# A change to a kernel

A Trainium2 kernel in raw Bass. Each change is traced through the code before it is run; then its result is given, and at the end why.

## The inputs

From the reference program:

~~~python
D_MODEL = 1024
BATCH = 1
SEQ = 1024
DEPTH = 1
DEC_BATCH = 8
DEC_SEQ = 1
PAST_LEN = 512
PAGE_SIZE = 128
N_HEADS = 8
HEAD_DIM = 64
D_ATTN = N_HEADS * 2 * HEAD_DIM
POOL_WINDOWS = (2, 4, 8, 16)
N_POOL_GROUPS = len(POOL_WINDOWS)
D_POOL = D_MODEL // 2
POOL_GROUP = D_POOL // N_POOL_GROUPS
POOL_BUF = max(POOL_WINDOWS) - 1
D_FF = 4 * D_MODEL
ROPE_THETA = 10000.0
Q_BLOCK = 128
RMS_EPS = 1e-6
SUBLN_EPS = 1e-5
NEG_INF = -1e30
OFF_Q = D_POOL
OFF_K = OFF_Q + D_ATTN
OFF_V = OFF_K + D_ATTN
OFF_G = OFF_V + D_ATTN
D_IN = OFF_G + 2 * D_MODEL
kernel_name = 'hybrid_pool_diffattn_decode_step'
_drawn_inputs = setup_inputs
def setup_inputs(seed: int = 0) -> dict:
    key = jax.random.key(seed)
    ks = jax.random.split(key, 24)
    f32 = jnp.float32
    def nrm(k, shape, scale):
        return jax.random.normal(k, shape, f32) * scale
    n_pages = PAST_LEN // PAGE_SIZE
    n_pool_pages = (DEC_BATCH * n_pages * 5) // 4
    page_table = jax.random.permutation(ks[5], n_pool_pages)[:DEC_BATCH * n_pages]
    page_table = page_table.reshape(DEC_BATCH, n_pages).astype(jnp.int32)
    return {
        'x_prompt': nrm(ks[0], (BATCH, SEQ, D_MODEL), 1.0),
        'x_sample': nrm(ks[1], (DEC_BATCH, DEC_SEQ, D_MODEL), 1.0),
        'state_pool': nrm(ks[2], (DEPTH, DEC_BATCH, POOL_BUF, D_POOL), 1.0),
        'cache_k': nrm(ks[3], (DEPTH, n_pool_pages, PAGE_SIZE, N_HEADS, 2 * HEAD_DIM), 1.0),
        'cache_v': nrm(ks[4], (DEPTH, n_pool_pages, PAGE_SIZE, N_HEADS, 2 * HEAD_DIM), 1.0),
        'page_table': page_table,
        'g_mix': 1.0 + nrm(ks[6], (DEPTH, D_MODEL), 0.05),
        'w_in': nrm(ks[7], (DEPTH, D_MODEL, D_IN), D_MODEL ** -0.5),
        'w_pool_grp': nrm(ks[8], (DEPTH, N_POOL_GROUPS, POOL_GROUP, POOL_GROUP), POOL_GROUP ** -0.5),
        'pool_scale': 1.0 + nrm(ks[9], (DEPTH, D_POOL), 0.1),
        'w_pool_proj': nrm(ks[10], (DEPTH, D_POOL, D_MODEL), D_POOL ** -0.5),
        'lambda_q1': nrm(ks[11], (DEPTH, HEAD_DIM), 0.1),
        'lambda_k1': nrm(ks[12], (DEPTH, HEAD_DIM), 0.1),
        'lambda_q2': nrm(ks[13], (DEPTH, HEAD_DIM), 0.1),
        'lambda_k2': nrm(ks[14], (DEPTH, HEAD_DIM), 0.1),
        'g_subln': 1.0 + nrm(ks[15], (DEPTH, 2 * HEAD_DIM), 0.05),
        'w_attn_proj': nrm(ks[16], (DEPTH, D_ATTN, D_MODEL), D_ATTN ** -0.5),
        'w_o': nrm(ks[17], (DEPTH, D_MODEL, D_MODEL), D_MODEL ** -0.5),
        'g_mlp': 1.0 + nrm(ks[18], (DEPTH, D_MODEL), 0.05),
        'w_up': nrm(ks[19], (DEPTH, D_MODEL, D_FF), D_MODEL ** -0.5),
        'w_down': nrm(ks[20], (DEPTH, D_FF, D_MODEL), D_FF ** -0.5),
        'g_final': 1.0 + nrm(ks[21], (D_MODEL,), 0.05),
    }
def setup_inputs(seed=0):
    import zlib
    import numpy as np
    out = dict(_drawn_inputs(seed))
    spreads = {}
    factors = {'lambda_k2': 3.796, 'g_subln': 2.8}
    for name, (base, spread) in spreads.items():
        noise = np.random.default_rng([zlib.crc32(name.encode()), seed]).standard_normal(out[name].shape)
        drawn = base * np.exp(spread * noise) if base else spread * noise
        out[name] = __import__('jax').numpy.asarray(drawn.astype(out[name].dtype))
    for name, factor in factors.items():
        out[name] = (out[name] * factor).astype(out[name].dtype)
    return out
~~~

## The kernel

This version passes the check below. Parts that the changes do not touch are left out, as marked.

~~~python
from contextlib import ExitStack
import concourse.bass as bass
from concourse import mybir
ALU = mybir.AluOpType
ACT = mybir.ActivationFunctionType
AX_X = mybir.AxisListType.X
F32 = mybir.dt.float32
F32R = mybir.dt.float32r
BF16 = mybir.dt.bfloat16
P = 128
D = 1024
KT = D // P
SEQ = 1024
DEC = 8
TOK = SEQ + DEC
NTT = SEQ // P
NCH = 3
CH = TOK // NCH
HEADS = 8
HD = 64
# ... lines 21 to 23 left out
NG = 4
D_POOL = NG * P
WINDOWS = (2, 4, 8, 16)
BUF = 15
PAD = BUF + 1
PAGES = 4
# ... lines 30 to 35 left out
RMS_EPS = 1e-6
# ... lines 37 to 39 left out
W_QKV = 4 * HEADS
RAW_QKV = 16 * HEADS
PART_A = [("u", 0), ("u", 1), ("gate", 6), ("grp", 0), ("u", 2), ("gate", 7), ("grp", 1), ("u", 3), ("grp", 2),
# ... lines 43 to 50 stand in the diff
S_ATTN = len(PART_A)
S_OUT = S_ATTN + KT
FG = 8
KH = KT // 2
NH = TOK // 2
CW = NH // 2
# ... lines 57 to 65 left out
def decoder_layer(nc, ins, outs):
# ... lines 67 to 78 left out
    def put(name, shape, dtype, at=None):
        size = 1
        for n in shape[1:]:
            size *= n
        size *= 2 if dtype == BF16 else 4
        off = cursor[0] if at is None else at
        t = nc.alloc_sbuf_tensor_at(name, shape, dtype, offset=off)
        end = (off + size + 31) // 32 * 32
        if at is None:
            cursor[0] = end
        return t, end
# ... lines 90 to 92 left out
    stat, _ = put("stat", [P, 64], F32)
# ... lines 94 to 96 left out
    ones, _ = put("ones", [P, P], F32)
    pages, _ = put("pages", [1, DEC * PAGES], mybir.dt.int32)
    base_h = cursor[0]
    h_hi, _ = put("h_hi", [P, KT, TOK], F32R)
    h_lo, _ = put("h_lo", [P, KT, TOK], F32R)
    w_raw, _ = put("w_raw", [P, 3, KT, P], F32)
    w_hi, _ = put("w_hi", [P, 3, KT, P], F32R)
    w_lo, _ = put("w_lo", [P, 3, KT, P], F32R)
# ... lines 105 to 140 left out
    full = KT * TOK * 4
    r2, r3, r4, tmp = base, base + full, base + 2 * full, base + 3 * full
    slot2 = [t for t in (base - 3 * 3 * KT * P * 4 + i * 3 * KT * P * 4 + 2 * KT * P * 4 for i in range(3))]
    kv_slots, _ = put("kv_pages", [P, 2, HEADS // 2 * TOK], F32, r2)
    kv_pg = kv_slots[:, :, 0:PAGES * D].rearrange("p s (g d) -> p s g d", g=PAGES)
    o_raw, _ = put("o_raw", [P, HEADS, TOK], F32, r2)
# ... lines 147 to 156 stand in the diff
    gx, _ = put("gx", [P, KT, TOK], F32, r3)
    ff_lo, a = put("ff_lo", [P, KH, TOK], F32R, r3)
    ff_hi, _ = put("ff_hi", [P, KH, TOK], F32R, a)
    ff_raw, _ = put("ff_raw", [P, KH, TOK], F32, r3)
    y_hi, a = put("y_hi", [P, NG, TOK], F32R, r4)
    y_lo, a = put("y_lo", [P, NG, TOK], F32R, a)
    smp_q, _ = put("smp_q", [P, D], F32, tmp)
    smp_k, _ = put("smp_k", [P, D], F32, r4 - 4 * D)
# ... lines 165 to 172 left out
    gate, t0 = put("gate", [P, TOK], F32, tmp)
# ... lines 174 to 178 left out
    us, a = put("us", [P, NG, DEC, 16], F32, a)
# ... lines 180 to 203 left out
    sq_sum, _ = put("sq_sum", [P, TOK], F32, tmp)
    diag, a = put("diag", [P, NTT + 1, P], F32, a)
    assert a <= nc.sbuf_usable_end
    r_bc, _ = put("r_bc", [P, TOK], F32, tmp)
    def combo(name, places):
        parts = []
        for i, at in enumerate(places):
# ... lines 211 to 230 left out
    for i, at in enumerate((ring_at, w0 + 6 * KT * P * 4, w0 + 5 * KT * P * 4)):
# ... lines 232 to 248 left out
    with ExitStack() as ctx:
        ps = ctx.enter_context(nc.psum_tensor("ps", [P, 8, 512], F32))
# ... lines 251 to 254 left out
        def sem(name):
            return ctx.enter_context(nc.semaphore(name))
# ... lines 257 to 263 left out
        s_whi, s_wlo = sem("w_hi_ready"), sem("w_lo_ready")
        s_z, s_zfree, s_qk = sem("z_ready"), sem("z_free"), sem("qk_rotated")
# ... lines 266 to 269 left out
        s_s, s_mx, s_nb, s_exp = sem("scores_ready"), sem("max_ready"), sem("bias_ready"), sem("exp_ready")
# ... lines 271 to 274 left out
        s_ont, s_one, s_ot = sem("onT_ready"), sem("onT_out"), sem("oT_stored")
        s_kv = [sem(f"kv_stored{i}") for i in range(2)]
        s_ones, s_tile, s_free = sem("ones_ready"), sem("product_ready"), [sem(f"product_out{i}") for i in range(2)]
# ... lines 278 to 282 left out
        s_pad, s_ust, s_us = sem("pad_ready"), sem("stateT_ready"), sem("stateT_out")
        s_osd, s_diag, s_rbc = sem("os_diag"), sem("diag_ready"), sem("r_bc_ready")
# ... lines 285 to 288 left out
        s_win, s_pooled, s_plhi, s_pllo, s_yhi = [sem(n) for n in ("window", "pooled", "pl_hi", "pl_lo", "y_hi")]
        s_tail, s_tailc, s_wghi, s_wglo = [sem(n) for n in ("tailT", "tail_out", "wg_hi", "wg_lo")]
        s_own, s_vt, s_vtc = sem("own_steps"), sem("vT_ready"), sem("vT_out")
        s_prod, s_kred, s_sct, s_soft, s_sexp = [sem(n) for n in ("k_products", "k_sums", "scoresT", "soft_steps",
                                                                  "sample_exp")]
# ... lines 294 to 299 stand in the diff
        s_gx, s_csum, s_chi, s_clo, s_mgf = [sem(n) for n in ("gained_x1", "combination_sums", "combinations_hi",
                                                              "combinations_lo", "merged_half_read")]
# ... lines 302 to 309 left out
        def rows(t):
            return P if t < NTT else DEC
        def toks(t):
            return slice(t * P, t * P + rows(t))
# ... lines 314 to 327 left out
        VS = 2
        def weighing(b, slot, g, n=PAGES // 2):
# ... lines 330 to 336 stand in the diff
            return ap.rearrange("p (c n) -> p c n", c=NCH)
        def part_a():
            l = 0
            for s_, (kind, n) in enumerate(PART_A):
                yield s_, kind, n, (s_ // 2, s_ % 2, l // 2, l % 2)
# ... lines 342 to 344 left out
        at = {(kind, n): t for s_, kind, n, t in part_a()}
# ... lines 346 to 371 left out
        def weight_sums(k):
            g, i = divmod(k, GROUP)
            if i >= 2 * W_BLOCKS:
                return 4 * 2 * (g + 1)
            p, i = divmod(i, W_BLOCKS)
            return 4 * (2 * g + p) + min(i, 4)
        def acc_a(p):
            return ps[:, 6:8, 0:CW] if p == 0 else ps[:, 0:2, 0:CW]
        acc_b, acc_c = ps[:, 4:6, 0:CW], ps[:, 2:4, 0:CW]
        def two(ap):
            return ap.rearrange("p (c n) -> p c n", c=2)
        def ff_place(q, c):
            return 2 * (q % 2) + c % 2, HALVES[1 - c // 2]
        def tile_done(eng, t):
            eng.wait_ge(s_tile, 2 * t[0] + t[1] + 1)
        def tile_out(eng, t):
            eng.wait_ge(s_free[t[1]], t[0] + 1)
        @block.sync
        def _(sp):
# ... lines 391 to 466 left out
            def load_keys(b):
                need(sp, s_kred, b - 1)
                load_pages(b, b % 2, cache_k, 0, PAGES, s_pg)
                sp.dma_start(q_bc[b % 2][:], q_scr[b:b + 1].to_broadcast([P, D])).then_inc(s_pg[b % 2], 16)
# ... lines 471 to 474 left out
            sp.wait_ge(s_wlo, W_QKV)
# ... lines 476 to 479 left out
            sp.dma_start(state[0:DEC * BUF], state_pool[0].rearrange("b r c -> (b r) c")).then_inc(s_state, 16)
            store_kv(HEADS - 1, 1)
# ... lines 482 to 494 stand in the diff
            load_keys(1)
            def store_tail():
                sp.wait_ge(s_tailc, 1)
                sp.dma_start(new_pool_p[0, 0], tail_st[0:BUF]).then_inc(s_out, 16)
                sp.dma_start(new_pool_s[0, :, BUF - 1], tail_st[BUF:BUF + DEC]).then_inc(s_out, 16)
# ... lines 500 to 566 left out
        def _(pe):
# ... lines 568 to 629 left out
            def weight_transposes(h, i, r, proj):
# ... lines 631 to 642 left out
                for k in blocks:
                    mm = pe.transpose(bank_t[r][:, (k - 4 * r) * P:(k - 4 * r + 1) * P],
                                      prob[:, i % 2, 0, k * P:(k + 1) * P], ident[:])
                mm.then_inc(s_at, 1)
            def values(h, par, i):
# ... lines 648 to 650 left out
                for k in range(i + 1):
                    for m, a in enumerate((aT_hi, aT_lo)):
                        mm = pe.matmul(bank_o[:, 0:2 * P], a[:, k * P:(k + 1) * P],
# ... lines 654 to 656 left out
            def out_transposes(h, par, r, banks):
                if r == 0:
                    pe.wait_ge(s_on, h + 1)
                for t in range(4 * r, 4 * r + 4):
                    mm = pe.transpose(banks[r][:, (t - 4 * r) * P:(t - 4 * r + 1) * P],
                                      o_st[:, par, t], ident[:])
                mm.then_inc(s_ont, 1)
            def product(t, a_hi, a_lo, kts, ready=None, r0=1, between=None, part=None, half_read=None,
                        read=None):
                sh, sp, lh, lp = t
                first, behind = part or (0, kts)
                if first == 0:
                    pe.wait_ge(s_wlo, W_QKV + 2 * lh + lp + 1)
                    need(pe, s_free[sp], sh)
                for kt in range(first, behind):
                    if ready is not None:
                        pe.wait_ge(ready, kt + r0)
                    mm = passes(sp, w_hi[:, lp, kt], w_lo[:, lp, kt], a_hi[:, kt], a_lo[:, kt], kt == 0, kt == kts - 1)
                    if half_read is not None and kt == kts // 2 - 1:
                        mm.then_inc(half_read, 1)
                    if read is not None and kt < kts - 1:
                        mm.then_inc(read, 1)
                    if between and kt in between:
                        between[kt]()
            def passes(sp, wh, wl, ah, al, first, last):
                for m, (w, a) in enumerate(((wh, ah), (wh, al), (wl, ah))):
                    for c in range(NCH):
                        mm = pe.matmul(ps[:, SET[sp] + c, 0:CH], w, a[:, c * CH:(c + 1) * CH],
                                       start=(first and m == 0), stop=(last and m == 2))
                if last:
                    mm.then_inc(s_tile, 1)
                return mm
            def head(h, par, proj, normed):
                def turn_qk(t):
                    if t == 0:
                        need(pe, s_atlo, 12 * h)
                    elif t >= 4:
                        pe.wait_ge(s_atlo, 12 * h + ROUNDS[t] + 2)
                    else:
                        pe.wait_ge(s_qklo, 8 * (h + 1) + t)
                    if t == 2 and normed:
# ... lines 698 to 703 stand in the diff
                            pe.wait_ge(s_qklo, NTT)
                            pe.wait_ge(s_zfree, NTT + 1)
                    elif not proj:
# ... lines 707 to 749 left out
                head(2 * p + 1, 1, True, True)
                head(2 * p + 2, 0, True, True)
# ... lines 752 to 758 stand in the diff
            def last_head_out():
                out_transposes(last, 1, 0, (ps[:, 6], ps[:, 7]))
                out_transposes(last, 1, 1, (ps[:, 6], ps[:, 7]))
            def state_transposes():
                pe.wait_ge(s_state, 16)
                pe.wait_ge(s_one, 2 * HEADS)
                n = DEC * BUF
                for g in range(NG):
                    mm = pe.transpose(ps[:, 6, g * n:(g + 1) * n], state[0:n, g * P:(g + 1) * P], ident[0:n, 0:n])
                mm.then_inc(s_ust, 1)
            def own_transposes():
                pe.wait_ge(s_smp, 48)
                pe.wait_ge(s_us, 1)
# ... lines 772 to 778 left out
            def tail_transpose(g):
                tile_out(pe, at["u", g])
                n = BUF + DEC
                pe.transpose(bank_o[0:n, g * P:(g + 1) * P], up[:, PAD + TOK - n:PAD + TOK], ident[:]).then_inc(s_tail, 1)
            def score_transposes():
                pe.wait_ge(s_kred, DEC)
                pe.wait_ge(s_vtc, 1)
                for g in range(PAGES):
                    mm = pe.transpose(ps[:, 6, g * P:(g + 1) * P], sc_all[:, g], ident[:])
# ... lines 788 to 795 left out
            def cached_values(b):
                pe.wait_ge(s_vout, 2)
                pe.wait_ge(s_vs, VS * (b + 1))
                for h in range(HEADS):
                    mm = pe.matmul(ps[:, 6, b * HEADS + h:b * HEADS + h + 1], kv_pg[:, b % 2, 0, h * P:(h + 1) * P],
                                   ones[:, 0:1], start=True, stop=True)
                mm.then_inc(s_v, 1)
# ... lines 803 to 805 left out
            def sample_norms():
                pe.wait_ge(s_osq, 3)
                pe.matmul(bank_o[0:n_bh, 0:1], o_s[:, 2], ones[:, 0:1], start=True, stop=True).then_inc(s_oss, 1)
            def spread_norms():
                pe.wait_ge(s_osd, 1)
                pe.matmul(bank_o[:, 64:64 + n_bh], ones[0:n_bh], o_s[0:n_bh, 3], start=True, stop=True).then_inc(s_oss, 1)
                pe.wait_ge(s_xs, 16)
                for k in range(KT):
                    mm = pe.transpose(ps[:, 6, k * DEC:(k + 1) * DEC], x_smp[0:DEC, k * P:(k + 1) * P],
                                      ident[0:DEC, 0:DEC])
# ... lines 816 to 827 stand in the diff
                            read=s_hread if (kind, n) == ("ga", KT - 1) else None)
                    if kind == "u":
                        tail_transpose(n - 1)
                elif kind == "grp":
                    if n == NG - 1:
                        tail_transpose(n)
# ... lines 834 to 852 left out
            for m in range(0, KT // 2):
                for par in range(2):
                    pe.wait_ge(s_xin[par], 16 * m + 16)
                    pe.wait_ge(s_xc, 2 * m + par + 1)
                    for k in range(NTT):
                        mm = pe.transpose(ps[:, 6 + k // 4, k % 4 * P:(k % 4 + 1) * P], x_nat[par][:, k], ident[:])
                    mm.then_inc(s_xt, 1)
                    product(out_tile(m, par), mg_hi, mg_lo, KT, s_mglo, half_read=s_mgf if 2 * m + par == KT - 1 else None)
            def token_sums():
                pe.wait_ge(s_sqs, KT + 1)
                pe.wait_ge(s_xc, KT + 1)
                for t in range(NTT + 1):
                    mm = pe.matmul(ps[0:rows(t), 0, t:t + 1], sq_sum[:, toks(t)], ones[:, 0:1], start=True, stop=True)
                mm.then_inc(s_n2, 1)
            def spread_factors():
                pe.wait_ge(s_diag, 1)
                for t in range(NTT):
                    mm = pe.matmul(ps[:, t // 4, t % 4 * P:(t % 4 + 1) * P], ones[:], diag[:, t], start=True, stop=True)
                mm.then_inc(s_n2, 1)
            def spread_sample_factors():
                pe.wait_ge(s_rbc, 1)
                pe.matmul(ps[:, 0, 0:DEC], ones[0:DEC], diag[0:DEC, NTT, 0:DEC], start=True, stop=True).then_inc(s_n2, 1)
            def half_product(k, acc, combination, opens, ready=(), between=None):
                pe.wait_ge(s_mlo, k + 1)
                wh, wl = ring[k % 3]
                kts = KH // len(combination)
                for kt in range(KH):
# ... lines 880 to 882 left out
                    for m, (w, a) in enumerate(((wh, th), (wh, tl), (wl, th))):
                        for c in range(2):
                            mm = pe.matmul(acc[:, c], w[:, kt], a[:, kt % kts, c * CW:(c + 1) * CW],
# ... lines 886 to 889 left out
                mm.then_inc(s_blk, 1)
            def up_pair(g, p):
                q, k = 2 * g + p, up_block(g, p, 0)
                first = q == 0
# ... lines 894 to 925 left out
            def down(g):
                q = 2 * g + 1
                for n in range(KT):
# ... lines 929 to 937 left out
                    for kt in range(KH):
                        if n == 0 and kt != 1:
                            pe.wait_ge(s_flo, 4 * q + (0, 0, 3, 4)[kt])
                        for m, (w, a) in enumerate(((wh, ff_hi), (wh, ff_lo), (wl, ff_hi))):
                            for c in range(NCH):
                                mm = pe.matmul(ps[:, SET[n % 2] + c, 0:CH], w[:, kt], a[:, kt, c * CH:(c + 1) * CH],
# ... lines 944 to 957 left out
        def _(act):
            def split_qkv(hn, quarters):
                for j in range(3):
                    act.wait_ge(s_raw[j], 16 * hn + 16)
                for q in quarters:
# ... lines 963 to 966 left out
                    part = slice(2 * q, 2 * q + 2)
# ... lines 968 to 1002 left out
            def o_out(h, par, i):
                act.wait_ge(s_o, 8 * h + i + 1)
                need(act, s_oe, 8 * h + i)
                act.activation(o_low[:], bank_o[:, P:2 * P], ACT.Copy, scale=rsum[:, i, 0:1]).then_inc(s_ol, 1)
# ... lines 1007 to 1010 left out
            def on_out(h, r, banks=bank_t[::-1]):
# ... lines 1012 to 1014 left out
                act.activation(oT_st[:, 512 * r:512 * r + 512], banks[r][:, 0:512], ACT.Copy,
                               scale=cols[:, 1:2]).then_inc(s_one, 1)
                if r == 1:
                    act.wait_ge(s_one, 2 * h + 2)
                    act.dma_start(oT_scr[bass.ds(h, 1)].rearrange("a e n -> e (a n)"), oT_st[:]).then_inc(s_ot, 16)
            def head(h, par, proj, normed):
# ... lines 1021 to 1029 stand in the diff
                        o_out(h - 1, 1 - par, NTT - 1)
                    if s >= 1:
# ... lines 1032 to 1054 left out
            for t in range(NTT + 4):
# ... lines 1056 to 1063 left out
                if t == NTT:
                    act.wait_ge(s_const, N_CONST)
                    act.wait_ge(s_lam_sum, 1)
                    act.activation(stat[:, 34:36], stat[:, 32:34], ACT.Exp).then_inc(s_lam_exp, 1)
# ... lines 1068 to 1072 left out
            def high(l):
                act.wait_ge(s_raw[l], RAW_QKV + 16)
                act.wait_ge(s_z, (NTT + 1) * HEADS)
                act.activation(w_hi[:, l], w_raw[:, l], ACT.Copy).then_inc(s_whi, 1)
            def next_high(t):
                sh, sp, lh, lp = t
                act.wait_ge(s_raw[lp], RAW_QKV + 16 * (lh + 2))
                tile_done(act, t)
                act.activation(w_hi[:, lp], w_raw[:, lp], ACT.Copy).then_inc(s_whi, 1)
# ... lines 1082 to 1096 stand in the diff
            def weigh_half(b):
                act.wait_ge(s_vlate[b % 2], 8 * PAGES * (b // 2 + 1))
                for g in range(PAGES // 2, PAGES):
                    for h in range(HEADS):
                        part = kv_pg[:, b % 2, g, h * P:(h + 1) * P]
                        done = act.activation(part, part, ACT.Copy, scale=a_all[:, g, b * HEADS + h:b * HEADS + h + 1])
                done.then_inc(s_vp, 1)
            def attention_high():
                act.wait_ge(s_osmp, 1)
                act.wait_ge(s_xt, 1)
                act.activation(xsT.rearrange("p k b -> p (k b)"), ps[:, 6, 0:64], ACT.Copy).then_inc(s_xc, 1)
                for h in range(HEADS):
# ... lines 1109 to 1111 left out
                    else:
                        tile_done(act, at["ga", KT - 1])
                    act.activation(o_hi[:, h], o_raw[:, h], ACT.Copy).then_inc(s_ohi, 1)
# ... lines 1115 to 1131 stand in the diff
                    if n < NG - 1:
                        pooled_high(n + 1)
                    else:
                        act.wait_ge(s_tail, NG)
                        act.activation(tail_st[0:BUF + DEC], bank_o[0:BUF + DEC, 0:D_POOL], ACT.Copy).then_inc(s_tailc, 1)
                elif kind == "gate":
# ... lines 1138 to 1188 left out
            for n in range(KT):
# ... lines 1190 to 1208 left out
                act.activation(gx[:, n], x1[:, n], ACT.Copy, scale=g_mlp_c[:, n:n + 1]).then_inc(s_gx, 1)
                if n < KH:
                    act.wait_ge(s_gx, n + 1)
                    act.activation(c_b11[0][0][:, n], gx[:, n, HALVES[0]], ACT.Copy).then_inc(s_chi, 1)
# ... lines 1213 to 1216 left out
                if n < KH:
                    act.wait_ge(s_csum, n + 1)
                    act.activation(c_t1[0][0][:, n], gx[:, n, HALVES[0]], ACT.Copy).then_inc(s_chi, 1)
                elif n == KT - 2:
                    block_high(1)
                elif n == KT - 1:
                    combination_high(c_t2[1], gx[:, 2:4, HALVES[0]], s_csum, 12)
            def copy_factors():
                act.wait_ge(s_n2, 2)
                act.activation(r_bc[:, 0:SEQ].rearrange("p (b n) -> p b n", b=2), ps[:, 0:2], ACT.Copy).then_inc(s_rbc, 1)
                act.wait_ge(s_n2, 3)
                act.activation(r_bc[:, SEQ:TOK], ps[:, 0, 0:DEC], ACT.Copy).then_inc(s_rbc, 1)
            def partial_out(q, i):
                block, acc = ((0, acc_a(q % 2)), (1, acc_b), (2, acc_a(q % 2)))[i]
                act.wait_ge(s_blk, up_block(q // 2, q % 2, block) + 1)
                if q:
                    act.wait_ge(s_ev, 3 * (q - 1) + (3, 2, 1)[i])
                elif i == 2:
                    act.wait_ge(s_sqs, KT + 1)
                act.activation(two(parts[i]), acc, ACT.Copy).then_inc(s_part, 1)
# ... lines 1237 to 1298 left out
        def _(dve):
# ... lines 1300 to 1383 left out
            def head(h, par, proj, normed, k_par):
                if proj:
                    split_qkv(h + 1, (2, 3) if normed else (0, 1, 2, 3))
                for s in range(NTT + 1):
# ... lines 1388 to 1394 left out
                    elif s == 0 and normed:
                        o_sum(h - 1, 1 - par, NTT - 1)
                    if s >= 1:
                        weight_low(h, s - 1, 0)
                    if s >= 5:
# ... lines 1400 to 1405 stand in the diff
                        rotate(h + 1, 1 - par, s, k_par)
                    if proj and s >= 1:
                        qk_low(h + 1, 1 - par, s - 1)
            def lambda_steps():
# ... lines 1410 to 1414 left out
                dve.tensor_reduce(stat[:, 32:34], lam_pr[:], AX_X, ALU.add).then_inc(s_lam_sum, 1)
            def lambda_ready():
                dve.wait_ge(s_lam_exp, 1)
                dve.tensor_tensor(stat[:, 36:37], stat[:, 35:36], stat[:, 34:35], ALU.subtract).then_inc(s_lam1, 1)
                dve.wait_ge(s_lam1, 1)
                dve.tensor_scalar(nlam[:], stat[:, 36:37], -LAM_INIT, None, ALU.add).then_inc(s_lam, 1)
# ... lines 1421 to 1427 left out
            for t in range(NTT + 5):
# ... lines 1429 to 1438 left out
                if t == NTT + 3:
                    dve.wait_ge(s_hlo, 2 * (NTT + 1))
                    h_rows = h_smp.rearrange("p k (j b) -> p k j b", b=DEC)
                    dve.tensor_copy(h_smp[:, :, 0:DEC], h_hi[:, :, SEQ:TOK]).then_inc(s_hs, 1)
# ... lines 1443 to 1455 left out
            def low(l):
                dve.wait_ge(s_whi, W_QKV + l + 1)
                dve.tensor_tensor(w_lo[:, l], w_raw[:, l], w_hi[:, l].bitcast(F32), ALU.subtract).then_inc(s_wlo, 1)
            def next_low(t):
# ... lines 1460 to 1471 stand in the diff
                src, reach = up, 1
                if g:
                    dve.wait_ge(s_pllo, g)
                for k in range(g + 1):
# ... lines 1476 to 1479 left out
                    dve.tensor_tensor(dst_[:, lo_:PAD + SEQ], src[:, lo_:PAD + SEQ], src[:, lo_ - reach:PAD + SEQ - reach],
                                      ALU.add).then_inc(s_win, 1)
                    src, reach = dst_, 2 * reach
                dve.tensor_copy(us[:, g, :, BUF], up[:, PAD + SEQ:PAD + TOK]).then_inc(s_ufx, 1)
                dve.wait_ge(s_win, done + g + 1)
                dve.tensor_tensor(ufix[:, 0:w - 1], src[:, PAD:PAD + w - 1], inv_n[:, 0:w - 1], ALU.mult)
# ... lines 1486 to 1491 stand in the diff
                dve.wait_ge(s_ufx, 2 * g + 2)
                dve.scalar_tensor_tensor(pooled[:, SEQ:TOK], ufix[:, 16:16 + DEC], 1.0 / w, us[:, g, :, BUF], ALU.mult,
                                         ALU.subtract)
                dve.tensor_tensor(pooled[:, 0:w - 1], ufix[:, 0:w - 1], up[:, PAD:PAD + w - 1],
                                  ALU.subtract).then_inc(s_pooled, 1)
            def pooled_low(g):
                dve.wait_ge(s_plhi, g + 1)
                dve.tensor_tensor(pl_lo[:], pooled[:], pl_hi[:].bitcast(F32), ALU.subtract).then_inc(s_pllo, 1)
            def own_scores():
# ... lines 1501 to 1504 left out
                dve.tensor_reduce(own_s[0:DEC], smp_q[0:DEC].rearrange("p (m e) -> p m e", e=HD), AX_X,
                                  ALU.add).then_inc(s_own, 1)
# ... lines 1507 to 1550 left out
            def sample_outputs():
# ... lines 1552 to 1557 left out
                dve.tensor_tensor(o_s[:, 0], ps[:, 6, 0:64], o_s[:, 1], ALU.add).then_inc(s_osq, 1)
                dve.wait_ge(s_osq, 2)
                dve.tensor_tensor(o_s[:, 2], o_s[:, 0], o_s[:, 0], ALU.mult).then_inc(s_osq, 1)
            def sample_scales():
                dve.wait_ge(s_oss, 1)
                n_bh = DEC * HEADS
                dve.tensor_scalar(dst[0:n_bh, 16:17], bank_o[0:n_bh, 0:1], 1.0 / DH, SUBLN_EPS, ALU.mult,
                                  ALU.add).then_inc(s_osv, 1)
                dve.wait_ge(s_osr, 1)
                dve.tensor_scalar(o_s[0:n_bh, 3], ident[0:n_bh, 0:n_bh], dst[0:n_bh, 17:18], None, ALU.mult).then_inc(s_osd, 1)
            def sample_rows():
                n_bh = DEC * HEADS
                dve.wait_ge(s_oss, 2)
                dve.scalar_tensor_tensor(o_raw[:, :, SEQ:TOK], o_s[:, 0].rearrange("p (b h) -> p h b", b=DEC), cols[:, 1:2],
                                         bank_o[:, 64:64 + n_bh].rearrange("p (b h) -> p h b", b=DEC), ALU.mult,
                                         ALU.mult).then_inc(s_osmp, 1)
            def attention_low():
# ... lines 1575 to 1583 stand in the diff
                    tile_out(dve, t)
                    pooling(n)
                    if n:
                        next_low(t)
                    if n == 1:
                        own_scores()
                    if n == 0:
# ... lines 1591 to 1597 stand in the diff
                    dve.scalar_tensor_tensor(chunks(y_lo[:, n]), psum_set(t[1]), scale_c[:, n:n + 1],
                                             chunks(y_hi[:, n].bitcast(F32)), ALU.mult,
                                             ALU.subtract).then_inc(s_free[t[1]], 1)
                    if n < NG - 1:
                        pooled_low(n + 1)
                elif kind == "ga":
# ... lines 1604 to 1617 left out
                    tile_out(dve, at["gate", n])
# ... lines 1619 to 1635 left out
                tile_out(dve, at["ga", n])
# ... lines 1637 to 1680 left out
            for n in range(KT):
# ... lines 1682 to 1711 left out
                dve.tensor_tensor(sq_sum[:], sq_sum[:], sq[:], ALU.add).then_inc(s_sqs, 1)
                if n == KT - 2:
# ... lines 1714 to 1719 left out
                    block_low(2)
                    block_sum(3)
                    t4_sum(0)
            def token_variances():
                dve.wait_ge(s_n2, 1)
                dve.tensor_scalar(stat[:, 16:16 + NTT], ps[:, 0, 0:NTT], 1.0 / D, RMS_EPS, ALU.mult, ALU.add)
                dve.tensor_scalar(stat[0:DEC, 24:25], ps[0:DEC, 0, NTT:NTT + 1], 1.0 / D, RMS_EPS, ALU.mult,
                                  ALU.add).then_inc(s_v2, 1)
            def token_diagonals():
                dve.wait_ge(s_r2, 1)
                dve.tensor_tensor(diag[:, 0:NTT], ident[:].unsqueeze(1).to_broadcast([P, NTT, P]),
                                  stat[:, 48:48 + NTT].unsqueeze(2).to_broadcast([P, NTT, P]), ALU.mult)
                dve.tensor_scalar(diag[0:DEC, NTT, 0:DEC], ident[0:DEC, 0:DEC], stat[0:DEC, 56:57], None,
                                  ALU.mult).then_inc(s_diag, 1)
            def raw_sum(q, c):
                kt, half = ff_place(q, c)
                block, acc, part, out = ((3, acc_b, part_u2, 3), (4, acc_a(q % 2), part_p5, 2), (5, acc_c, part_p1, 1))[c]
                dve.wait_ge(s_blk, up_block(q // 2, q % 2, block) + 1)
                dve.wait_ge(s_part, 3 * q + out)
                dve.tensor_tensor(two(ff_raw[:, kt, half]), acc, two(part), ALU.add).then_inc(s_ev, 1)
            def scaled(q, c):
                kt, half = ff_place(q, c)
                if q == 0 and c == 0:
                    dve.wait_ge(s_rbc, 2)
# ... lines 1744 to 1851 left out
        def _(pool):
# ... lines 1853 to 1881 left out
            pool.memset(ones[:], 1.0).then_inc(s_ones, 1)
# ... lines 1883 to 1887 left out
                    rotated(0, 0, t - 3)
            head(0, 0, True, False)
# ... lines 1890 to 1899 stand in the diff
            pool.wait_ge(s_v2, 1)
            pool.tensor_tensor(stat[:, 48:48 + NTT], stat[:, 16:16 + NTT], half_neg[:, 0:NTT], ALU.pow)
            pool.tensor_tensor(stat[0:DEC, 56:57], stat[0:DEC, 24:25], half_neg[0:DEC, 0:1], ALU.pow).then_inc(s_r2, 1)
            for t in range(NTT + 1):
                n = rows(t)
                pool.wait_ge(s_yv, t + 1)
                pool.tensor_tensor(stat[0:n, 48 + t % 16:49 + t % 16], stat[0:n, 16 + t:17 + t], half_neg[0:n, 0:1],
# ... lines 1907 to 1949 left out
~~~

## The check

Each version is built for the chip and then run in the instruction-level simulator with its race detector on. The run must end, and the outputs must be finite and agree with the reference within bounds. A version can fail by a data race, a semaphore race, a deadlock, NaN or inf, wrong values, a read of memory that it has not written, or a refusal by the build. The simulator fills memory that was never written with NaN and refuses most reads of bytes that still belong to an earlier tile.

## Change 1, to the kernel above

~~~diff
--- before.py
+++ after.py
@@ -43,8 +43,9 @@
           ("gate", 0), ("grp", 3), ("pool", 0), ("gate", 1), ("pool", 1), ("gate", 2), ("pool", 2), ("gate", 3), ("pool", 3),
           ("gate", 4), ("pool", 4), ("gate", 5), ("pool", 5), ("pool", 6), ("pool", 7)] + [("ga", n) for n in range(KT)]
 N_EARLY = 6
+FILL = 12
 OWN_AT, SCORES_AT, SELECT_AT, TAIL_AT = 5, 20, 21, 10
-REDUCE_AT = (2, 6, 10, 12, 13, 15, 16, 18)
+REDUCE_AT = (0, 6, 10, 12, 13, 15, 16, 18)
 V_LATE_AT = REDUCE_AT[6:] + (22, 23, 23, 24, 25, 26)
 V_FRONT_AT = REDUCE_AT[6:] + (22, 23, 24, 25, 26, 27)
 O_LOAD_AT = (28, 29)
@@ -147,10 +148,10 @@
     o_lo, _ = put("o_lo", [P, HEADS, TOK], F32R, r2)
     x1, _ = put("x1", [P, KT, TOK], F32, r2)
     x1_chunks = x1.rearrange("p k (c n) -> p k c n", c=NCH)
-    up, a = put("up", [P, PAD + TOK], F32, r2 + full - 4 * (TOK - SEQ) * PAGES)
+    pooled, a = put("pooled", [P, TOK], F32, r2 + full - 4 * (TOK - SEQ) * PAGES)
+    pl_hi, a = put("pl_hi", [P, TOK], F32R, a)
+    up, a = put("up", [P, PAD + TOK], F32, a)
     win, a = put("win", [P, 2, PAD + SEQ], F32, a)
-    pooled, a = put("pooled", [P, TOK], F32, a)
-    pl_hi, a = put("pl_hi", [P, TOK], F32R, a)
     pl_lo, a = put("pl_lo", [P, TOK], F32R, a)
     assert a <= r4 - 4 * D
     merged, _ = put("merged", [P, KT, TOK], F32, r3)
@@ -294,6 +295,7 @@
         s_sela, s_vout, s_v, s_osq, s_oss, s_osv, s_osr, s_osmp = [sem(n) for n in (
             "sel_weights", "v_out", "v_ready", "os_steps", "os_sum", "os_var", "os_rstd", "os_ready")]
         s_hread = sem("h_low_read")
+        s_u0, s_u0e = sem("first_chunk"), sem("first_chunk_out")
         s_ohi, s_olo, s_addm, s_mghi, s_mglo = [sem(n) for n in ("o_hi", "o_lo", "merged_added", "mg_hi", "mg_lo")]
         s_xt, s_xc, s_sqr, s_sqs = sem("xT_ready"), sem("xT_out"), sem("x1_squares"), sem("squares_added")
         s_n2, s_v2, s_r2 = [sem(n) for n in ("n2_sum", "n2_var", "n2_rstd")]
@@ -330,7 +332,7 @@
             part = kv_pg[:, slot, g:g + n].rearrange("p g (h e) -> p g h e", h=HEADS)
             w = a_all[:, g:g + n, bass.ds(b * HEADS, HEADS)]
             return part, part, w.unsqueeze(3).to_broadcast([P, n, HEADS, P])
-        SET = (3, 0)
+        SET = (0, 3)
         def psum_set(sp):
             return ps[:, SET[sp]:SET[sp] + NCH, 0:CH]
         def chunks(ap):
@@ -482,13 +484,13 @@
             load_a(2)
             load_a(3)
             sp.dma_start(new_pool_s[0, :, 0:BUF - 1], state_pool[0, :, 1:BUF]).then_inc(s_out, 16)
-            sp.wait_ge(s_one, 2 * HEADS)
             for s_ in s_kv:
                 sp.wait_ge(s_, 80 * HEADS // 2)
+            load_keys(0)
+            sp.wait_ge(s_one, 2 * HEADS)
             sp.dma_start(smp_q[0:DEC], q_scr).then_inc(s_smp, 16)
             sp.dma_start(smp_k[0:DEC], new_k_s[0, :, 0].rearrange("b h e -> b (h e)")).then_inc(s_smp, 16)
             sp.dma_start(smp_v[0:DEC], new_v_s[0, :, 0].rearrange("b h e -> b (h e)")).then_inc(s_smp, 16)
-            load_keys(0)
             sp.wait_ge(s_ot, 16 * HEADS)
             sp.dma_start(sel[:], c_sel).then_inc(s_sel, 16)
             sp.dma_start(eye8[0:DEC], c_eye8).then_inc(s_sel, 16)
@@ -698,6 +700,8 @@
                         pe.wait_ge(s_one, 2 * h - 1)
                     qk_transposes(h + 1, 1 - par, t)
                 for s in range(NTT + 1):
+                    if not proj and 2 <= s < NTT:
+                        first_tile((s - 2) * FILL, (s - 1) * FILL)
                     if s < NTT:
                         scores(h, par, s)
                         if not normed and s == 0:
@@ -752,7 +756,21 @@
             last = HEADS - 1
             u_tiles = [t for s_, kind, n, t in part_a() if kind == "u"]
             def first_product(first, behind):
-                product(u_tiles[0], h_hi, h_lo, KT, part=(first, behind))
+                product(u_tiles[1], h_hi, h_lo, KT, part=(first, behind))
+            def first_tile(first, behind):
+                for i in range(first, behind):
+                    c, k = divmod(i, 3 * KT)
+                    kt, m = divmod(k, 3)
+                    if i == 0:
+                        pe.wait_ge(s_wlo, W_QKV + 1)
+                        pe.wait_ge(s_zfree, (NTT + 1) * HEADS - 1)
+                    elif k == 0:
+                        pe.wait_ge(s_u0e, c)
+                    w, a = ((w_hi, h_hi), (w_hi, h_lo), (w_lo, h_hi))[m]
+                    mm = pe.matmul(ps[:, 0, 0:CH], w[:, 0, kt], a[:, kt, c * CH:(c + 1) * CH], start=(k == 0),
+                                   stop=(k == 3 * KT - 1))
+                    if k == 3 * KT - 1:
+                        mm.then_inc(s_u0 if c < NCH - 1 else s_tile, 1)
             head(last, 1, False, True)
             values(last, 1, NTT - 1)
             first_product(6, KT)
@@ -816,12 +834,14 @@
                 mm.then_inc(s_xt, 1)
             def values_of(b):
                 return lambda: cached_values(b)
-            beside = {("u", 1): {1: last_head_out, 3: state_transposes}, ("ga", 0): {3: values_of(1)},
+            def first_tail():
+                tail_transpose(0)
+            beside = {("gate", 6): {1: last_head_out, 3: state_transposes, 5: first_tail}, ("ga", 0): {3: values_of(1)},
                       ("ga", 6): {3: values_of(7), 6: sample_norms}, ("ga", 7): {1: spread_norms}}
             beside.update({("ga", b - 1): {3: values_of(b)} for b in range(2, DEC - 1)})
             pe.wait_ge(s_atlo, 12 * HEADS)
             for s_, kind, n, t in part_a():
-                if s_ == 0:
+                if s_ < 2:
                     continue
                 if kind in ("u", "gate", "ga"):
                     product(t, h_hi, h_lo, KT, between=beside.get((kind, n)),
@@ -1021,9 +1041,13 @@
                 if proj:
                     split_qkv(h + 1, (2, 3) if normed else (0, 1, 2, 3))
                 for s in range(NTT + 1):
+                    if not proj and s in (3, 5, 7):
+                        first_out((s - 3) // 2)
                     if s < NTT:
                         exps(h, s, 0)
                         exps(h, s, 1)
+                    if not proj and s in (0, 4):
+                        high(s // 4)
                     if s >= 2:
                         o_out(h, par, s - 2)
                     elif s == 0 and normed:
@@ -1082,15 +1106,21 @@
             def sigmoid(t, place=None):
                 tile_done(act, t)
                 act.activation(chunks(gate) if place is None else place, psum_set(t[1]), ACT.Sigmoid).then_inc(s_free[t[1]], 1)
-            high(0)
-            high(1)
+            def first_out(c):
+                if c < NCH - 1:
+                    act.wait_ge(s_u0, c + 1)
+                else:
+                    act.wait_ge(s_pad, 1)
+                    tile_done(act, at["u", 0])
+                act.activation(up[:, PAD + c * CH:PAD + (c + 1) * CH], ps[:, 0, 0:CH],
+                               ACT.Copy).then_inc(s_u0e if c < NCH - 1 else s_free[0], 1)
             head(HEADS - 1, 1, False, True)
+            next_high(at["u", 0])
             o_out(HEADS - 1, 1, NTT - 1)
             o_squares(HEADS - 1, 1, NTT - 1)
             on_out(HEADS - 1, 0, (ps[:, 6], ps[:, 7]))
             on_out(HEADS - 1, 1, (ps[:, 6], ps[:, 7]))
             act.wait_ge(s_one, 2 * HEADS)
-            act.wait_ge(s_pad, 1)
             def pooled_high(g):
                 act.wait_ge(s_pooled, g + 1)
                 act.activation(pl_hi[:], pooled[:], ACT.Copy).then_inc(s_plhi, 1)
@@ -1115,17 +1145,16 @@
             last_pool = None
             for s_, kind, n, t in part_a():
                 if kind == "u":
-                    tile_done(act, t)
-                    if n:
-                        act.wait_ge(s_tail, n)
-                        act.wait_ge(s_pooled, n)
-                    act.activation(chunks(up[:, PAD:PAD + TOK]), psum_set(t[1]), ACT.Copy).then_inc(s_free[t[1]], 1)
                     if n == 0:
                         act.wait_ge(s_in2, 32)
                         act.activation(wg_hi[:], wg_raw[:], ACT.Copy).then_inc(s_wghi, 1)
+                        pooled_high(0)
+                        continue
+                    tile_done(act, t)
+                    act.wait_ge(s_tail, n)
+                    act.wait_ge(s_pooled, n)
+                    act.activation(chunks(up[:, PAD:PAD + TOK]), psum_set(t[1]), ACT.Copy).then_inc(s_free[t[1]], 1)
                     next_high(t)
-                    if n == 0:
-                        pooled_high(0)
                 elif kind == "grp":
                     tile_done(act, t)
                     act.activation(chunks(y_hi[:, n]), psum_set(t[1]), ACT.Copy, scale=scale_c[:, n:n + 1]).then_inc(s_yhi, 1)
@@ -1400,6 +1429,8 @@
                         weight_low(h, s - 1, 1)
                     if s < NTT:
                         weights(h, s)
+                    if not proj and s in (0, 4):
+                        low(s // 4)
                     if s == NTT and h < HEADS - 2:
                         split_qkv(h + 2, (0, 1))
                     if proj:
@@ -1460,12 +1491,12 @@
                 sh, sp, lh, lp = t
                 dve.wait_ge(s_whi, W_QKV + 2 * lh + lp + 3)
                 dve.tensor_tensor(w_lo[:, lp], w_raw[:, lp], w_hi[:, lp].bitcast(F32), ALU.subtract).then_inc(s_wlo, 1)
-            low(0)
-            low(1)
             head(HEADS - 1, 1, False, True, 0)
+            next_low(at["u", 0])
             o_sum(HEADS - 1, 1, NTT - 1)
             normed_head(HEADS - 1, 1)
-            dve.wait_ge(s_one, 2 * HEADS)
+            for s_ in s_kv:
+                dve.wait_ge(s_, 80 * HEADS // 2)
             def pooling(g):
                 w = WINDOWS[g]
                 done = sum(range(1, g + 1))
@@ -1486,6 +1517,9 @@
                 dve.scalar_tensor_tensor(pooled[:, w - 1:SEQ], src[:, PAD + w - 1:PAD + SEQ], 1.0 / w,
                                          up[:, PAD + w - 1:PAD + SEQ], ALU.mult, ALU.subtract)
                 if g == 0:
+                    dve.wait_ge(s_ust, 1)
+                    dve.tensor_copy(us[:, :, :, 0:BUF], ps[:, 6, 0:NG * DEC * BUF].rearrange(
+                        "p (g b r) -> p g b r", g=NG, b=DEC)).then_inc(s_us, 1)
                     dve.wait_ge(s_us, 1)
                 dve.wait_ge(s_ufx, 2 * g + 1)
                 dve.tensor_reduce(ufix[:, 16:16 + DEC], us[:, g, :, 16 - w:16], AX_X, ALU.add).then_inc(s_ufx, 1)
@@ -1575,9 +1609,6 @@
                 for h in range(HEADS):
                     dve.wait_ge(s_ohi, h + 1)
                     dve.tensor_tensor(o_lo[:, h], o_raw[:, h], o_hi[:, h].bitcast(F32), ALU.subtract).then_inc(s_olo, 1)
-            dve.wait_ge(s_ust, 1)
-            dve.tensor_copy(us[:, :, :, 0:BUF], ps[:, 6, 0:NG * DEC * BUF].rearrange("p (g b r) -> p g b r", g=NG, b=DEC)
-                            ).then_inc(s_us, 1)
             dve.wait_ge(s_in2, 32)
             for s_, kind, n, t in part_a():
                 if kind == "u":
@@ -1591,7 +1622,6 @@
                         dve.wait_ge(s_wghi, 1)
                         dve.tensor_tensor(wg_lo[:], wg_raw[:], wg_hi[:].bitcast(F32), ALU.subtract).then_inc(s_wglo, 1)
                         pooled_low(0)
-                        next_low(t)
                 elif kind == "grp":
                     tile_done(dve, t)
                     dve.wait_ge(s_yhi, n + 1)
@@ -1890,10 +1920,10 @@
             for p in range(0, HEADS // 2 - 1):
                 head(2 * p + 1, 1, True, True)
                 head(2 * p + 2, 0, True, True)
+            pool.wait_ge(s_s, 16 * (HEADS - 1))
+            pool.memset(up[:, 0:PAD], 0.0).then_inc(s_pad, 1)
             head(HEADS - 1, 1, False, True)
             rstd_head(HEADS - 1)
-            pool.wait_ge(s_one, 2 * HEADS)
-            pool.memset(up[:, 0:PAD], 0.0).then_inc(s_pad, 1)
             pool.wait_ge(s_osv, 1)
             n_bh = DEC * HEADS
             pool.tensor_tensor(dst[0:n_bh, 17:18], dst[0:n_bh, 16:17], half_neg[0:n_bh, 0:1], ALU.pow).then_inc(s_osr, 1)
~~~

### Trace

1. The hunks, in order.
- `FILL = 12`; `REDUCE_AT[0]` goes from 2 to 0.
- `pooled` and `pl_hi` now precede `up`.
- New semaphores `s_u0`, `s_u0e`.
- `SET` goes from (3, 0) to (0, 3).
- SP: `load_keys(0)` moves ahead of the wait on `s_one`.
- PE: `first_tile` forms u0 in bank 0 during the last head; `first_product` takes u1; the `beside` entries move to gate 6, with a new `first_tail`.
- ACT: `high` and `first_out` go inside the last head, `next_high` goes after it, and the u branch is rearranged.
- DVE: `low` goes inside the head, `next_low` goes after it, the wait on `s_one` becomes a wait on `s_kv`, and the `us` copy moves into `pooling(0)`.
- Pool: the pad memset moves before the last head.

2. Layout. `full` is 8*1032*4 = 33024 bytes, and the chain starts at r3 - 128.
- `pooled` ends at r3+4000, `pl_hi` at r3+8128, `up` (1040*4 = 4160) at r3+12288, `win` (8320) at r3+20608, `pl_lo` at r3+24736.
- The assertion limit is r3+28928. The total is unchanged, so the assertion holds.
- `kv_pg` slot 1 ends at r2 + 4*(4128+4096) = r3 - 128, so it does not meet `pooled`.

3. Does `first_tile` cover all the work? The trips are s = 2..7. Trip 2 gives i = 0..11, trip 3 gives 12..23, trip 7 gives 60..71. That is 3 chunks of 24, with `start` at k = 0 and `stop` at k = 23. Chunks 0 and 1 raise `s_u0`, and chunk 2 raises `s_tile` to 1. Each chunk holds all 8 kt and 3 passes over 344 columns, so no sum is missing. Bank 0 is reused only after `s_u0e` reaches c.

4. Can ACT and PE block each other? ACT at s = 3 waits for `s_u0` = 1, which PE raises before `scores` of s = 3. PE at s = 4 waits for `s_u0e` = 1, which ACT gives at its s = 3 before `exps` of 3. The same pattern holds at s = 5/6. At s = 7 ACT waits for `s_tile` = 1 from PE's s = 7 call. `s_pad` comes from Pool before its last head, after `s_s` >= 112. No cycle shows.

5. Bank 0 at the first write: the wait on `s_zfree` asks 71, not 72. Could tile 71 still sit in bank 0? The z bank map is left out. PE also waits for `s_wlo` >= 33. That follows `low(0)`, which follows `high(0)` with `s_z` >= 72, and both stand on their queues after the preceding head's work. The Trainium skill calls the ScalarE and VectorE queues strict FIFO. If those engines read z, the reads are behind this wait.

6. Weight counts. `high` and `low` give 33 and 34. `next_high(u0)` and `next_low(u0)` give 35, and gate 6 (l = 2) needs W_QKV+3 = 35. u1's pair gives 36 for u2. The removed n == 0 calls are replaced exactly. `w_hi[0]` is overwritten only after `s_tile` >= 1, when u0's matmuls are over.

7. Does `pooling(0)` hang on `s_ust`? State transposes are now in gate 6 at kt = 3. They need `s_one` = 16, which comes from ACT's `on_out` before its loop, fed by `last_head_out` at kt = 1 and by `normed_head` before DVE's loop. Gate 6 needs `s_free[0]` = 1 from `first_out(2)`, and has it. All of these precede the wait, so it is met.

8. Tail of u0. `first_tail` reads `up` after `s_free[0]` >= 1. ACT overwrites `up` for u1 after `s_tail` >= 1 and `s_pooled` >= 1. The skip `s_ < 2` drops the old `tail_transpose(0)`, so `s_tail` is still raised once per group.

9. Early writes over attention buffers. `load_keys(0)`, `up`, `win` and the first `us` column no longer wait for `s_one`. The tensors lying beneath are in the left-out lines, so only waits such as `s_kv`, `s_s` and, for `up`, `s_u0` are visible. This stays open and decides nothing.

10. The `SET` swap reaches past part A. Who uses banks 3-5 after the last out tile? PART_A has 32 entries and S_OUT is 40, so an output tile's parity equals its set index. Out tile 7 has sp = 1. Its product was in banks 0-2 and is now in banks 3-5. The fixed accumulators did not move: `acc_a(0)` is 6:8, `acc_b` is `ps[:, 4:6]`, `acc_c` is 2:4.

11. The first up pair puts block 0 in banks 6-7 and block 1 in banks 4-5. Before, banks 4-5 had held tile 6, which was evacuated earlier, while tile 7 could still be read from 0-2. Now block 1 lands where tile 7 may still be being read. Printed in `half_product`: the wait `s_mlo` >= k+1 and the `ready` argument for the operands. ACT converts block 1's weights at `n == KT - 2`, one step before tile 7's. `c_t1` is made for n < KH. None of these visibly follows the read of tile 7. `token_sums` waits for `s_sqs` >= KT+1, but its place is not printed, and the waits in `up_pair` are also left out.

12. The same swap in `down`: n = 7 uses `SET[1]`, formerly banks 0-2, now 3-5. The next group's pair has q even, and its block 1 again writes banks 4-5, right behind n = 7. Formerly those banks held n = 6. No hunk touches these waits. For down n = 0 (banks 0-2 now), both old and new sets include a bank of `acc_c`.

13. Consequence: the Trainium skill says a TensorE write and another engine's read in one bank and quadrant must be guarded by semaphore, and hardware does not stall. With guards written for the old assignment, PE's start on banks 4-5 is unordered against the reading of tile 7.

14. Weighing. Part A's counts close. The least certain places are the fixed-bank accumulators behind the swapped set, then the early reuse of attention memory. Both would show as an unordered access before wrong values. The hidden waits could still cover them, so the forecast of a data race is held with moderate confidence.

Verdict before the run: it fails with a data race (chance of passing: 42 in 100).

### Result

The version failed with a data race.

~~~text
PsumBankConflict: PSUM bank conflict (core 0): PE WRITE(ps) and the earlier DVE READ(ps) both use PSUM bank 4, partitions 0-31, and nothing orders them: the earlier instruction is DVE instruction #1219 and engine PE is only synchronized with DVE instructions through #1210.
Prior Instruction I-20072 : DVE TensorTensor wait:S[xT_out]>=9 out=[dt.float32@x1_98_set+7224:[[8256, 128], [1, 1032]]] in=[dt.float32@ps_set+1536:[[4096, 128], [512, 3], [1, 344]], dt.float32@xT_148_set+1032:[[2064, 128], [1, 1032]]] op=AluOpType.add  update:S[product_out1]++1
Current Instruction I-9150 :  PE Matmult wait:S[mlp_w_lo]>=2 out=[dt.float32@ps_set+2048:[[4096, 128], [1, 258]]] in=[dt.float32r@t1_hi0_154_set:[[2064, 128], [1, 258]], dt.float32r@m_hi1_179_set:[[512, 128], [1, 128]]] start_tensor_calc=True stop_tensor_calc=False tile_size=(128, 128) tile_position=(0, 0) 
~~~

## Trying a fix

Step 11 found it. DVE #1219 reads tile 7 from offset 1536, banks 3-5, and raises `s_free[1]`; PE's block 1 writes offset 2048, bank 4, after `s_mlo` >= 2, synchronized only through #1210. Moving `acc_b`, `acc_a(1)` and the factor banks also covers step 12.

~~~diff
--- before.py
+++ after.py
@@ -379,6 +379,6 @@
             return 4 * (2 * g + p) + min(i, 4)
         def acc_a(p):
-            return ps[:, 6:8, 0:CW] if p == 0 else ps[:, 0:2, 0:CW]
-        acc_b, acc_c = ps[:, 4:6, 0:CW], ps[:, 2:4, 0:CW]
+            return ps[:, 6:8, 0:CW] if p == 0 else ps[:, 4:6, 0:CW]
+        acc_b, acc_c = ps[:, 0:2, 0:CW], ps[:, 2:4, 0:CW]
         def two(ap):
             return ap.rearrange("p (c n) -> p c n", c=2)
@@ -883,14 +883,14 @@
                 pe.wait_ge(s_xc, KT + 1)
                 for t in range(NTT + 1):
-                    mm = pe.matmul(ps[0:rows(t), 0, t:t + 1], sq_sum[:, toks(t)], ones[:, 0:1], start=True, stop=True)
+                    mm = pe.matmul(ps[0:rows(t), 4, t:t + 1], sq_sum[:, toks(t)], ones[:, 0:1], start=True, stop=True)
                 mm.then_inc(s_n2, 1)
             def spread_factors():
                 pe.wait_ge(s_diag, 1)
                 for t in range(NTT):
-                    mm = pe.matmul(ps[:, t // 4, t % 4 * P:(t % 4 + 1) * P], ones[:], diag[:, t], start=True, stop=True)
+                    mm = pe.matmul(ps[:, 4 + t // 4, t % 4 * P:(t % 4 + 1) * P], ones[:], diag[:, t], start=True, stop=True)
                 mm.then_inc(s_n2, 1)
             def spread_sample_factors():
                 pe.wait_ge(s_rbc, 1)
-                pe.matmul(ps[:, 0, 0:DEC], ones[0:DEC], diag[0:DEC, NTT, 0:DEC], start=True, stop=True).then_inc(s_n2, 1)
+                pe.matmul(ps[:, 4, 0:DEC], ones[0:DEC], diag[0:DEC, NTT, 0:DEC], start=True, stop=True).then_inc(s_n2, 1)
             def half_product(k, acc, combination, opens, ready=(), between=None):
                 pe.wait_ge(s_mlo, k + 1)
@@ -1253,7 +1253,7 @@
             def copy_factors():
                 act.wait_ge(s_n2, 2)
-                act.activation(r_bc[:, 0:SEQ].rearrange("p (b n) -> p b n", b=2), ps[:, 0:2], ACT.Copy).then_inc(s_rbc, 1)
+                act.activation(r_bc[:, 0:SEQ].rearrange("p (b n) -> p b n", b=2), ps[:, 4:6], ACT.Copy).then_inc(s_rbc, 1)
                 act.wait_ge(s_n2, 3)
-                act.activation(r_bc[:, SEQ:TOK], ps[:, 0, 0:DEC], ACT.Copy).then_inc(s_rbc, 1)
+                act.activation(r_bc[:, SEQ:TOK], ps[:, 4, 0:DEC], ACT.Copy).then_inc(s_rbc, 1)
             def partial_out(q, i):
                 block, acc = ((0, acc_a(q % 2)), (1, acc_b), (2, acc_a(q % 2)))[i]
@@ -1753,6 +1753,6 @@
             def token_variances():
                 dve.wait_ge(s_n2, 1)
-                dve.tensor_scalar(stat[:, 16:16 + NTT], ps[:, 0, 0:NTT], 1.0 / D, RMS_EPS, ALU.mult, ALU.add)
-                dve.tensor_scalar(stat[0:DEC, 24:25], ps[0:DEC, 0, NTT:NTT + 1], 1.0 / D, RMS_EPS, ALU.mult,
+                dve.tensor_scalar(stat[:, 16:16 + NTT], ps[:, 4, 0:NTT], 1.0 / D, RMS_EPS, ALU.mult, ALU.add)
+                dve.tensor_scalar(stat[0:DEC, 24:25], ps[0:DEC, 4, NTT:NTT + 1], 1.0 / D, RMS_EPS, ALU.mult,
                                   ALU.add).then_inc(s_v2, 1)
             def token_diagonals():
~~~

The accumulators now move with `SET`: block 1 follows tile 6 in banks 0-2, while tile 7 keeps banks 3-5 until the token sums, which wait for `s_sqs`, reuse bank 4. The first pair leaves banks 4-5 to the factors, as it formerly left 0-1. No semaphore count or space total changes. The remaining risk is a left-out line with literal banks, likely in the final norm, or a wrong value hidden so far; passing is more likely than not. Chance of passing: 70 in 100.

The patched version passed the check.

The pass confirms the repair for the whole simulated run, `down` included, though the patched version was not run on a chip. It cures the fault by placement: no wait is added, and `SET = (0, 3)` with the early first tile is kept. That step 12's pair is ordered leaned on left-out waits, as the forecast did on unseen literal banks. The run tested neither the accumulator edits nor the factor edits alone. No other printed place needs mending.

## Why change 1 failed

The deciding rule is in the Trainium skill's PSUM page: a TensorE write and a VectorE read of one bank and quadrant must be ordered, whichever columns each touches. Before the change, placement protected these lines: under `SET = (3, 0)` odd output tiles sat in banks 0-2, away from `acc_b`. On a chip an overlap raises a collision error and the read may return wrong data, so the fault is real there too.

The trace in hindsight. The forecast was right. Steps 10, 11 and 13 decided it. Step 12 recounts the banks correctly, and the run that failed did not speak of its `down` case; the patched version has moved `acc_b` off the banks of n = 7, back onto those of n = 6 as before the change. Step 2 miscounts `up`: `PAD + TOK` is 1048 columns, not 1040, so `up` takes 4192 bytes and ends at r3+12320, `win` ends at r3+20640 and `pl_lo` at r3+24768. The assertion still holds, and the slip decided nothing. Step 9 rested on left-out lines; the pass of the patched version, which keeps those early writes, closes it for the simulator. Steps 5 and 11 leaned on unseen lines: the failing run settles 11, and the pass settles 5 for the simulator.

To carry over. When a change swaps which PSUM banks a parity of product tiles uses, list every fixed-bank accumulator and scratch that follows those tiles, and check that each first write is ordered after the last read of the tile that now precedes it in its banks.
